# A change to a kernel

A Trainium2 kernel in raw Bass. Each change is traced through the code before it is run; then its result is given, and at the end why.

## The inputs

From the reference program:

~~~python
D_MODEL = 1024
BATCH = 1
SEQ = 1024
DEPTH = 2
DEC_BATCH = 8
DEC_SEQ = 16
PAST_LEN = 512
CHUNK = 64
Q_BLOCK = 128
N_A = DEPTH // 2
N_B = DEPTH - N_A
M_HEADS = 4
M_DK = D_MODEL // (2 * M_HEADS)
M_DV = D_MODEL // M_HEADS
M_QK = M_HEADS * M_DK
M_V = M_HEADS * M_DV
M_PROJ = 2 * M_QK + M_V + D_MODEL + 2 * M_HEADS
DA_HEADS = 8
DA_DH = D_MODEL // (2 * DA_HEADS)
DA_Q = DA_HEADS * 2 * DA_DH
FFN_HIDDEN = -(-8 * D_MODEL // (3 * 256)) * 256
N_BUCKETS = 32
MAX_DISTANCE = 128
EPS = 1e-6
kernel_name = 'yoco_mlstm_diffattn_stream_step'
_drawn_inputs = setup_inputs
def setup_inputs(seed: int = 0) -> dict:
    key = jax.random.key(seed)
    ks = jax.random.split(key, 32)
    nrm = lambda k, shape, s=1.0: jax.random.normal(k, shape, jnp.float32) * s
    D = D_MODEL
    b_gate = jnp.concatenate([nrm(ks[10], (N_A, M_HEADS), 0.1),
                              3.0 + 3.0 * jax.random.uniform(ks[11], (N_A, M_HEADS), jnp.float32)], axis=-1)
    return {
        'x_prompt': nrm(ks[0], (BATCH, SEQ, D)),
        'x_sample': nrm(ks[1], (DEC_BATCH, DEC_SEQ, D)),
        'state_C': nrm(ks[2], (N_A, DEC_BATCH, M_HEADS, M_DV, M_DK), 0.5),
        'state_n': nrm(ks[3], (N_A, DEC_BATCH, M_HEADS, M_DK)),
        'state_m': nrm(ks[4], (N_A, DEC_BATCH, M_HEADS)),
        'cache_k': nrm(ks[5], (DEC_BATCH, PAST_LEN, DA_HEADS, 2, DA_DH)),
        'cache_v': nrm(ks[6], (DEC_BATCH, PAST_LEN, DA_HEADS, 2 * DA_DH)),
        'norm_g': 1.0 + nrm(ks[7], (DEPTH, 4, D), 0.02),
        'mlstm_w_in': nrm(ks[8], (N_A, D, M_PROJ), D ** -0.5),
        'mlstm_b_gate': b_gate,
        'mlstm_g_head': 1.0 + nrm(ks[12], (N_A, M_HEADS, M_DV), 0.02),
        'mlstm_w_out': nrm(ks[13], (N_A, M_V, D), M_V ** -0.5),
        'kv_g': 1.0 + nrm(ks[14], (D,), 0.02),
        'kv_w': nrm(ks[15], (D, 2 * DA_Q), D ** -0.5),
        'rel_bias': nrm(ks[16], (N_BUCKETS, DA_HEADS), 0.5),
        'diff_w_q': nrm(ks[17], (N_B, D, DA_Q), D ** -0.5),
        'diff_lam_q1': nrm(ks[18], (N_B, DA_DH), 0.1),
        'diff_lam_k1': nrm(ks[19], (N_B, DA_DH), 0.1),
        'diff_lam_q2': nrm(ks[20], (N_B, DA_DH), 0.1),
        'diff_lam_k2': nrm(ks[21], (N_B, DA_DH), 0.1),
        'diff_g_head': 1.0 + nrm(ks[22], (N_B, 2 * DA_DH), 0.02),
        'diff_w_o': nrm(ks[23], (N_B, DA_Q, D), DA_Q ** -0.5),
        'ffn_w_in': nrm(ks[24], (DEPTH, D, 2 * FFN_HIDDEN), D ** -0.5),
        'ffn_w_out': nrm(ks[25], (DEPTH, FFN_HIDDEN, D), FFN_HIDDEN ** -0.5),
    }
def setup_inputs(seed=0):
    import zlib
    import numpy as np
    out = dict(_drawn_inputs(seed))
    spreads = {}
    factors = {'kv_g': 2.873, 'diff_g_head': 6.0}
    for name, (base, spread) in spreads.items():
        noise = np.random.default_rng([zlib.crc32(name.encode()), seed]).standard_normal(out[name].shape)
        drawn = base * np.exp(spread * noise) if base else spread * noise
        out[name] = __import__('jax').numpy.asarray(drawn.astype(out[name].dtype))
    for name, factor in factors.items():
        out[name] = (out[name] * factor).astype(out[name].dtype)
    return out
~~~

## The kernel

This version passes the check below. Parts that the changes do not touch are left out, as marked.

~~~python
from contextlib import ExitStack
import math
import numpy as np
import concourse.bass as bass
from concourse import mybir
F32 = mybir.dt.float32
F32R = mybir.dt.float32r
ALU = mybir.AluOpType
ACT = mybir.ActivationFunctionType
AX_X = mybir.AxisListType.X
P = 128
D = 1024
SEQ = 1024
NB = 8
SL = 16
PAST = 512
T = SEQ + NB * SL
NT = T // P
KT = D // P
TC = 384
NC = T // TC
TQ = T // 4
# ... lines 23 to 26 left out
FF = 2816
FG = FF // 256
NBUCK = 32
# ... lines 30 to 35 left out
C_ID, C_ONE, C_MP, C_MS = 0, 128, 256, 384
# ... lines 37 to 69 left out
def bucket_onehot():
    rel = np.arange(TBL) - (NEAR - 1)
    half = NBUCK // 2
# ... lines 73 to 78 left out
UNITS = {"gates": 1, "q_m": 4, "k_m": 4, "v_m": 8, "o_m": 8, "out_m": 8, "ffn0": 6 * FG,
         "q_a": 8, "k_a": 8, "v_a": 8, "out_a": 8, "ffn1": 6 * FG}
GROUPS = {"norm_in": 1, "gates": 1, "q_m": 4, "k_m": 4, "v_m": 8, "o_m": 8, "out_m": 8,
          "post0": 1, "ffn0": 12 * FG, "post1": 1, "q_a": 8, "k_a": 8, "v_a": 8,
          "out_a": 8, "post2": 1, "ffn1": 12 * FG, "post3": 1}
def starts(sizes):
    at, out = 0, {}
    for name, n in sizes.items():
        out[name] = at
        at += n
    out["end"] = at
    return out
U0 = starts(UNITS)
G0 = starts(GROUPS)
SPLITS = ["in", "out_m", "ffn0", "q_a", "kv_a", "out_a", "ffn1"]
# ... lines 94 to 103 stand in the diff
          y_prompt, y_sample, p_C, p_n, p_m, p_k, p_v, s_C, s_n, s_m, s_k, s_v):
    ctx = ExitStack()
    with ctx, nc.allow_non_contiguous_dma(reason="a few gates, stabilisers and tables of rows"):
        def sem(name):
            return ctx.enter_context(nc.semaphore(name))
        base = -(-nc.sbuf_base // 32) * 32
        FB = KT * T * 4
        def at(name, off, shape, dt=F32):
# ... lines 112 to 121 left out
        F0 = at("F0", base, [P, KT, T])
        F1 = at("F1", base + FB, [P, KT, T])
        XB = base + 2 * FB
        XHI = at("XHI", XB, [P, KT, T], F32R)
        XLO = at("XLO", XB + FB, [P, KT, T], F32R)
        keep = Region(base + 4 * FB, nc.sbuf_usable_end)
        WRAW = [keep(f"WRAW{s}", [P, 8, P]) for s in range(2)]
        WHI = [keep(f"WHI{s}", [P, 8, P], F32R) for s in range(2)]
        WLO = [keep(f"WLO{s}", [P, 8, P], F32R) for s in range(2)]
        CST = keep("CST", [P, C_N])
        GROW = keep("GROW", [81, P])
        GALL = keep("GALL", [P, 81])
        GN = GALL[:, 0:64].rearrange("p (l n k) -> p l n k", l=2, n=4)
# ... lines 135 to 137 left out
        EPSC = keep("EPSC", [P, 1])
        ZERO = keep("ZERO", [P, 8])
        BG = keep("BG", [36, 1])
        RS = keep("RS", [P, T])
        HALF = keep("HALF", [P, DH])
        VT = RS
        RT = keep("RT", [P, NT])
        W = (keep.at, nc.sbuf_usable_end)
        r = Region(*W)
        ACC = r("ACC", [P, T])
        SQ = [r(f"SQ{i}", [P, T]) for i in range(2)]
# ... lines 149 to 151 left out
        ACCX = r("ACCX", [P, T])
        SQX = [r(f"SQX{i}", [P, T]) for i in range(2)]
# ... lines 154 to 157 left out
        HHI = r("HHI", [P, 2, T], F32R)
        HLO = r("HLO", [P, 2, T], F32R)
# ... lines 160 to 176 left out
        COL = r("COL", [P, P])
# ... lines 178 to 193 left out
        QM = r("QM", [P, NB, P])
# ... lines 195 to 244 left out
        PS = ctx.enter_context(nc.psum_tensor("PS", [P, 8, 512], F32))
        def G(o):
            s = o % 2
            return PS[:, 3 * s:3 * s + 3, 0:TC]
# ... lines 249 to 252 left out
        ones = CST[:, C_ONE:C_ONE + P]
# ... lines 254 to 274 left out
        w_split = sem("w_split")
        unit_free = sem("unit_free")
        group_ready = sem("group_ready")
        group_free = [sem(f"group_free{s}") for s in range(2)]
        x_hi = sem("x_hi")
        x_split = sem("x_split")
# ... lines 281 to 287 left out
        sq_ready = sem("sq_ready")
        sq_used = sem("sq_used")
        acc_ready = sem("acc_ready")
        rt_ready = sem("rt_ready")
        rs_ready = sem("rs_ready")
        res_mul = sem("res_mul")
        pre_sum = sem("pre_sum")
        pre_rt = sem("pre_rt")
# ... lines 296 to 302 stand in the diff
        gate_act = sem("gate_act")
        nt_tr = sem("nt_tr")
# ... lines 305 to 309 left out
        hh_ready = sem("hh_ready")
        h_ready = sem("h_ready")
        def bc(ap, n):
            return bass.AP(ap.tensor, ap.offset, [list(x) for x in ap.ap] + [[0, n]])
# ... lines 314 to 321 stand in the diff
        B_KN, B_R, B_S, B_NUM, B_SMALL = 6, 2, 3, 4, 7
        X_N, X_COL, X_CTN = 64, 128, 256
# ... lines 324 to 368 left out
        CI, CA, CM, CW = 0, 32, 64, 96
# ... lines 370 to 761 left out
        def low_plain(dve, low, which):
            src, n = (F0, 1) if which == "m" else (F1, 5)
# ... lines 764 to 832 left out
            return P1[n % 2] if j else P0[n % 3]
        def table_sp(sp):
# ... lines 835 to 841 stand in the diff
                for h in range(4):
                    for j in range(2):
                        p0 = 32 * h + SL * j
                        sp.dma_start(BS[p0:p0 + SL, hg, :], bass.AP(TB.tensor, (4 * hg + h) * TBL + P - SL, [[1, SL], [1, 144]])
                                     ).then_inc(at_const, 16)
            for n, v in enumerate((lam_q1, lam_k1, lam_q2, lam_k2)):
                sp.dma_start(LQ[:, n, :], bass.AP(v.tensor, v.offset, [[0, P], [1, 64]])).then_inc(at_const, 16)
        def attention_sp(sp):
            sp.wait_ge(nsv_sent, VSTORED)
# ... lines 851 to 905 left out
        def attention_pe(pe):
# ... lines 907 to 929 left out
            def out_half(c):
                i, half = c // 2, c % 2
# ... lines 932 to 998 left out
            def s_scores(m):
# ... lines 1000 to 1004 left out
                for h in range(4):
                    r0 = 32 * h
                    pe.matmul(PS[r0:r0 + 32, 4, :], QZ[:, b, 4 * hg + h, :], KTS[:, h, :], start=True, stop=True,
                              tile_position=(0, r0))
# ... lines 1009 to 1264 left out
        def store_y_pe(pe):
            def turn(n):
# ... lines 1267 to 1276 left out
                dst = y_pair(kind, i)
# ... lines 1278 to 1326 left out
        def _(sp):
# ... lines 1328 to 1339 left out
            def load(par, u, src):
                sp.wait_ge(w_split, u + 1)
                dst = WRAW[par][:, :, :]
                if src.shape[1] == 2:
                    dst = dst.rearrange("p (k m) c -> p k (m c)", k=2)
# ... lines 1345 to 1349 left out
            def columns(name, view, col0=0):
                u0 = U0[name]
# ... lines 1352 to 1354 left out
            def ffn(name):
                layer, u0 = FFN_L[name], U0[name]
                fi = f_in[:, layer]
                fo = f_out[:, layer]
                par = [(u0 + 1 + n) % 2 for n in range(2)]
                load(u0 % 2, u0, fi[:, :, 0:P])
                def group(g, last):
                    u = u0 + 1 + 6 * g
                    load(par[0], u, fi[:, :, bass.ds(FF + 256 * g, P)])
                    load(par[1], u + 1, fi[:, :, bass.ds(P + 256 * g, P)])
                    load(par[0], u + 2, fi[:, :, bass.ds(FF + P + 256 * g, P)])
                    k = 3
                    if not last:
                        load(par[1], u + 3, fi[:, :, bass.ds(256 + 256 * g, P)])
                        k = 4
                    for j in range(2):
                        src = fo[:, bass.ds(g, 1), :, j * 512:(j + 1) * 512]
                        load(par[(k + j) % 2], u + k + j, src.rearrange("p a k m -> p (a k) m"))
                with sp.Fori(0, FG - 1) as g:
                    group(g, False)
                group(FG - 1, True)
# ... lines 1376 to 1394 left out
        def _(pool):
# ... lines 1396 to 1404 left out
            def split(par, u, landed):
# ... lines 1406 to 1411 left out
            def pair(first, i):
                for j in range(2):
                    par = (first + j) % 2
# ... lines 1415 to 1440 left out
            single(U0["ffn1"] + 1)
            pool.wait_ge(f1_dead, 2)
            pool.memset(F1[:, :, :], 0.0).then_inc(f1_zero, 1)
            run(U0["ffn1"] + 2, 64)
# ... lines 1445 to 1454 stand in the diff
                if signals is None:
                    signals = first
                for c in range(NC):
                    mm = pe.matmul(out[:, c, :], wh, rhs_hi[:, chunk(c)], start=first, stop=False)
                    if signals and c == 0:
                        mm.then_inc(unit_free, 1)
                for c in range(NC):
                    pe.matmul(out[:, c, :], wh, rhs_lo[:, chunk(c)], start=False, stop=False)
                for c in range(NC):
                    mm = pe.matmul(out[:, c, :], wl, rhs_hi[:, chunk(c)], start=False, stop=last)
                return mm
            def unit_in(u, upar, o0, ostep, i, split=None, between=None):
                pe.wait_ge(w_split, u + 3)
# ... lines 1468 to 1508 stand in the diff
                for j in range(2):
                    mm = pe.matmul(PS[:, 6 + j, 0:TQ], ones[32 * j:32 * j + 1, :], RQ[32 * j:32 * j + 1, :], start=True, stop=True)
                mm.then_inc(pre_bc, 1)
            def spread_last(norm):
                n = PRES.index(norm)
                pe.wait_ge(pre_cp, 2 * n + 1)
# ... lines 1515 to 1521 stand in the diff
                    for j in range(first, 2):
# ... lines 1523 to 1530 stand in the diff
                    pe.wait_ge(group_free[par], o // 2 + 2 + i)
                    pe.wait_ge(nt_cp, 2 * (first + n) + 1 + 2 * 2 * i)
# ... lines 1533 to 1535 left out
                def turn_last(n, i):
                    pe.wait_ge(nt_cp, 2 * (first + n) + 2 + 2 * 2 * i)
                    pe.transpose(PS[:, 6, 0:P], vt[:, tile(NT - 1)], ident).then_inc(nt_tr, 1)
                def unit(j, i, turns, split=None):
# ... lines 1540 to 1545 left out
                    unit_in(u0 + j + 2 * i, (u0 + j) % 2, o, 2, i, split, between).then_inc(group_ready, 1)
                unit(0, 0, False, split)
                unit(1, 0, True)
                with pe.Fori(1, UNITS[name] // 2) as i:
                    unit(0, i, True)
                    unit(1, i, True)
# ... lines 1552 to 1573 stand in the diff
                    for k in range(first, n):
                        unit_in(u + k, par[k % 2], o0 + 1 + k, 12, g).then_inc(group_ready, 1)
                    for j in range(2):
                        upar = par[(n + j) % 2]
                        pe.wait_ge(w_split, u + n + j + 3)
                        order = [(m, k) for m in range(4) for k in range(2)]
                        if last and j == 0:
# ... lines 1581 to 1591 stand in the diff
                with pe.Fori(1, FG - 1) as g:
                    group(g, False)
                group(FG - 1, True)
# ... lines 1595 to 1613 left out
            for t in range(NT):
                mm = pe.matmul(G(G0["norm_in"])[:, t // 3, (t % 3) * P:(t % 3 + 1) * P], bc(RT[:, t], P), ident, start=True, stop=True)
                if t == 0:
                    mm.then_inc(unit_free, 1)
            mm.then_inc(group_ready, 1)
            first_two(0, G0["gates"], 0)
            linear("q_m", begun=1)
            linear("k_m")
# ... lines 1622 to 1671 stand in the diff
                act.activation(RQ[:, :], PS[:, 7, 0:TQ], ACT.Ln, bias=EPSC[:, 0:1], scale=1.0 / D)
                act.drain()
# ... lines 1674 to 1692 stand in the diff
            def evacuate(name, dst, fn=ACT.Copy, scale=1.0):
                o0, n = G0[name], GROUPS[name]
                with act.Fori(0, n // 2) as i:
                    for j in range(2):
                        act.wait_ge(group_ready, o0 + j + 1 + 2 * i)
                        out = dst[:, bass.ds(j + 2 * i, 1), :].rearrange("p a (c t) -> p (a c) t", c=NC)
                        act.activation(out, G(o0 + j), fn, scale=scale).then_inc(group_free[(o0 + j) % 2], 1)
# ... lines 1700 to 1717 left out
            def ffn(name):
                l = FFN_L[name]
                def gate(n):
                    act.wait_ge(sg_raw, n)
                    act.activation(SG[:, :, :], SG[:, :, :], ACT.Silu)
                    act.drain().then_inc(sg_ready, 1)
                def hidden(t, n):
                    act.wait_ge(hf_ready, n + 1)
                    act.activation(HHI[:, t, :].rearrange("p (c t) -> p c t", c=NC), HF[:, :, :], ACT.Copy).then_inc(hh_ready, 1)
                h0 = 2 * FG * l
                gate(1 + h0)
                def group(g, last):
                    hidden(0, h0 + 1 + 2 * g)
                    gate(h0 + 2 + 2 * g)
                    hidden(1, h0 + 2 + 2 * g)
                    if not last:
                        gate(h0 + 3 + 2 * g)
                with act.Fori(0, FG - 1) as g:
                    group(g, False)
                group(FG - 1, True)
            def load_x(i):
                src = xp[:, i, :] if i < NT - 1 else xs
# ... lines 1740 to 1753 left out
            act.dma_start(XS, F0[:, :, :]).then_inc(x_saved, 16)
            act.wait_ge(w_split, 2)
            act.activation(RT[:, :], RT[:, :], ACT.Ln, bias=EPSC[:, 0:1], scale=1.0 / D)
            act.drain()
            act.activation(RT[:, :], RT[:, :], ACT.Exp, scale=-0.5).then_inc(rt_ready, 1)
            act.wait_ge(group_ready, G0["norm_in"] + 1)
            act.activation(RS[:, :].rearrange("p (c t) -> p c t", c=NC), G(G0["norm_in"]), ACT.Copy
                           ).then_inc(group_free[G0["norm_in"] % 2], 1)
            act.drain().then_inc(rs_ready, 1)
# ... lines 1763 to 1769 stand in the diff
            act.activation(BR[:, :], LF[:, :], ACT.Abs)
            act.drain()
            act.activation(BR[:, :], BR[:, :], ACT.Exp, scale=-1.0)
            act.drain()
            act.activation(BR[:, :], BR[:, :], ACT.Ln, bias=CST[0:MH, C_ONE:C_ONE + 1]).then_inc(gate_act, 1)
# ... lines 1775 to 1777 left out
            act.activation(ROWS[0:MH, :], LF[:, :], ACT.Exp).then_inc(gate_act, 1)
            act.wait_ge(gate_dve, 3)
            act.activation(ROWS[64:64 + MH, :], BR[:, :], ACT.Exp, scale=-1.0)
            act.activation(ROWS[96:96 + MH, :], LF[:, :], ACT.Exp).then_inc(gate_act, 1)
            act.dma_start(p_m.rearrange("a b h -> h (a b)"), BR[:, SEQ - 1:SEQ]).then_inc(m_out, 16)
            act.dma_start(s_m.rearrange("a b h -> h (a b)"), BR[:, SEQ + SL - 1::SL]).then_inc(m_out, 16)
            evacuate("k_m", F1[:, 4:8, :], scale=DK ** -0.5)
            values("v_m", NSV, vsc[:, 0:NT - 1, :], vsc[:, NT - 1, :], 0)
            act.wait_ge(x_saved, 16)
            evacuate("o_m", F0, ACT.Sigmoid)
# ... lines 1788 to 1819 stand in the diff
        def _(dve):
            def add_squares(name, k, acc, sq):
                if k == 0 or k == KT - 1:
                    return
                dve.wait_ge(sq_ready, squares_ready(name, k))
                dve.drain()
                if k == 1:
                    dve.tensor_tensor(acc[:, :], sq[0][:, :], sq[1][:, :], ALU.add).then_inc(sq_used, 2)
                else:
# ... lines 1829 to 1838 stand in the diff
                    dve.drain()
                    dve.scalar_tensor_tensor(XN[k % 2][:, :], F0[:, k, :], gain(k), RS[:, :], ALU.mult,
                                             ALU.mult).then_inc(xn_ready, 1)
                    if k:
# ... lines 1843 to 1860 stand in the diff
                    for j in range(2):
                        dve.wait_ge(group_ready, o0 + j + 1 + 2 * i)
                        out = F1[:, bass.ds(j + 2 * i, 1), :].rearrange("p a (c t) -> p (a c) t", c=NC)
                        dve.scalar_tensor_tensor(out, G(o0 + j), 0.125, RS[:, :].rearrange("p (c t) -> p c t", c=NC), ALU.mult,
                                                 ALU.mult).then_inc(group_free[(o0 + j) % 2], 1)
# ... lines 1866 to 1877 left out
            def ffn(name):
# ... lines 1879 to 1897 left out
                def group(g, last):
# ... lines 1899 to 1902 left out
                    if not last:
                        gate(o0 + 4, g, 12)
                    n = 3 if last else 4
# ... lines 1906 to 1914 stand in the diff
                            add_squares(POSTS[1 + 2 * l], m - 1, ACCX, SQX)
                gate(o0, 0, 0)
                scaled_gate(h0 + 1)
                with dve.Fori(0, FG - 1) as g:
# ... lines 1919 to 1970 left out
            for sample in (False, True):
                n = SL if sample else P
                v = by_chunk(RR, sample)
                dve.tensor_tensor(by_chunk(LF, sample), by_chunk(IG, sample), bc(v[:, :, n - 1], n), ALU.subtract)
            dve.drain().then_inc(gate_dve, 1)
            mlstm_dve(dve)
            low_plain(dve, low, "m")
# ... lines 1978 to 1990 stand in the diff
                low_gain(4, k, lambda k: GKV[:, k:k + 1])
            dve.wait_ge(x_saved, 32)
            evacuate_values("k_a", UNITS["v_m"], F0)
            evacuate_values("v_a", UNITS["v_m"] + UNITS["k_a"])
            attention_dve(dve)
            low_plain(dve, low, "a")
# ... lines 1997 to 2004 stand in the diff
            store_y_dve(dve)
_INS = ['x_prompt', 'x_sample', 'state_C', 'state_n', 'state_m', 'cache_k', 'cache_v', 'norm_g', 'mlstm_w_in',
# ... lines 2007 to 2027 left out
~~~

## The check

Each version is built for the chip and then run in the instruction-level simulator with its race detector on. The run must end, and the outputs must be finite and agree with the reference within bounds. A version can fail by a data race, a semaphore race, a deadlock, NaN or inf, wrong values, a read of memory that it has not written, or a refusal by the build. The simulator fills memory that was never written with NaN and refuses most reads of bytes that still belong to an earlier tile.

## Change 1, to the kernel above

~~~diff
--- before.py
+++ after.py
@@ -94,10 +94,16 @@
 POSTS = ["post0", "post1", "post2", "post3"]
 PRES = ["pre0", "pre1", "pre2"]
 NORMS = ["norm_in", "post0", "pre0", "post1", "pre1", "post2", "pre2", "post3"]
-def squares_ready(name, k):
-    return KT * (NORMS.index(name) - 1) + k + 1
-def squares_used(name, k):
-    return (KT - 1) * (NORMS.index(name) - 1) + k + 1
+NCK = NC * KT
+SQ_AT = starts({n: NCK if n in PRES else KT if n == "post3" else KT - 1 + NC for n in POSTS[:1] + [
+    m for p in zip(PRES, POSTS[1:]) for m in p]})
+USED_AT = starts({n: NCK - 1 if n in PRES else KT - 1 for n in list(SQ_AT)[:-1]})
+X_AT = starts({n: NCK if n in ("ffn0", "q_a", "ffn1") else KT for n in SPLITS})
+RS_AT = starts({n: 2 if n in POSTS else 1 for n in NORMS})
+def squares_ready(name, n):
+    return SQ_AT[name] + n + 1
+def squares_used(name, n):
+    return USED_AT[name] + n + 1
 def build(nc, x_prompt, x_sample, state_C, state_n, state_m, cache_k, cache_v, norm_g, mlstm_w_in,
           mlstm_b_gate, mlstm_g_head, mlstm_w_out, kv_g, kv_w, rel_bias, diff_w_q, lam_q1, lam_k1,
           lam_q2, lam_k2, diff_g_head, diff_w_o, ffn_w_in, ffn_w_out, consts, resets, onehot,
@@ -296,7 +302,10 @@
         pre_bc = sem("pre_bc")
         pre_cp = sem("pre_cp")
         sg_raw = sem("sg_raw")
-        res_ready = [sem("res_even"), sem("res_odd")]
+        res_ready = sem("res_ready")
+        last_part = sem("last_part")
+        post_part = sem("post_part")
+        f1_part = sem("f1_part")
         f1_dead = sem("f1_dead")
         f1_zero = sem("f1_zero")
         gate_dve = sem("gate_dve")
@@ -314,8 +323,10 @@
         def rep(ap, n):
             a = [list(x) for x in ap.ap]
             return bass.AP(ap.tensor, ap.offset, [a[0], [0, n]] + a[1:])
-        def updated(eng, n, k):
-            eng.wait_ge(res_ready[k % 2], n * KT // 2 + k // 2 + 1)
+        def updated(eng, name, step):
+            eng.wait_ge(res_ready, NCK * PRES.index(name) + step + 1)
+        def chunk(c):
+            return slice(c * TC, (c + 1) * TC)
         FFN_L = {"ffn0": 0, "ffn1": 1}
         def tile(i):
             return slice(i * P, (i + 1) * P)
@@ -835,7 +846,7 @@
             sp.wait_ge(tb_cp, 1)
             sp.dma_start(TB, TBS[:, :]).then_inc(tb_out, 16)
         def tables_sp(sp):
-            sp.wait_ge(x_split, 5 * KT)
+            sp.wait_ge(x_split, X_AT["out_a"])
             sp.wait_ge(tb_out, 16)
             sp.dma_start(RAWB[:, :, :], bass.AP(TB.tensor, 0, [[1, P], [TBL, DH], [1, NEAR]])).then_inc(at_const, 16)
             for hg in range(2):
@@ -1445,10 +1456,18 @@
             store_y_pool(pool)
         @blocks.tensor
         def _(pe):
-            def chunk(c):
-                return slice(c * TC, (c + 1) * TC)
             def free_wait(o0, step, i):
                 pe.wait_ge(group_free[o0 % 2], o0 // 2 + 1 + (step // 2) * i)
+            def three_late(out, par, kt, m, rhs_hi, rhs_lo, low_ready):
+                wh = WHI[par][:, kt, m:m + P]
+                wl = WLO[par][:, kt, m:m + P]
+                for w in (wh, wl):
+                    for c in range(NC):
+                        pe.matmul(out[:, c, :], w, rhs_hi[:, chunk(c)], start=False, stop=False)
+                pe.wait_ge(h_ready, low_ready)
+                for c in range(NC):
+                    mm = pe.matmul(out[:, c, :], wh, rhs_lo[:, chunk(c)], start=False, stop=True)
+                return mm
             def three(out, par, kt, m, rhs_hi, rhs_lo, first, last, signals=None):
                 wh = WHI[par][:, kt, m:m + P]
                 wl = WLO[par][:, kt, m:m + P]
@@ -1468,41 +1487,71 @@
                 free_wait(o0, ostep, i)
                 for k in range(KT):
                     if split is not None:
-                        pe.wait_ge(x_split, KT * split + k + 1)
+                        pe.wait_ge(x_split, X_AT[SPLITS[split]] + k + 1)
                     if between is not None:
                         between(k)
                     mm = three(G(o0), upar, k, 0, XHI[:, k, :], XLO[:, k, :], k == 0, k == KT - 1)
                 return mm
-            def first_two(u, o, split, norm=None):
+            def first_two(u, o, split):
                 pe.wait_ge(w_split, u + 4)
                 free_wait(o, 0, 0)
                 free_wait(o + 1, 0, 0)
                 lag = 3
                 for step in range(KT + lag):
-                    if norm is not None and step == KT + lag - 1:
-                        spread_root(norm)
                     for j, k in ((0, step), (1, step - lag)):
                         if not 0 <= k < KT:
                             continue
                         if j == 0:
-                            pe.wait_ge(x_split, KT * split + k + 1)
+                            pe.wait_ge(x_split, X_AT[SPLITS[split]] + k + 1)
                         mm = three(G(o + j), (u + j) % 2, k, 0, XHI[:, k, :], XLO[:, k, :], k == 0, k == KT - 1,
                                    j == 1 and step == KT)
                         if k == KT - 1:
                             mm.then_inc(group_ready, 1)
-                    if norm is not None and step < KT:
+            def three_part(out, par, kt, m, rhs_hi, rhs_lo, c, first, last, signals=False):
+                wh = WHI[par][:, kt, m:m + P]
+                wl = WLO[par][:, kt, m:m + P]
+                mm = pe.matmul(out[:, c, :], wh, rhs_hi[:, chunk(c)], start=first, stop=False)
+                if signals:
+                    mm.then_inc(unit_free, 1)
+                pe.matmul(out[:, c, :], wh, rhs_lo[:, chunk(c)], start=False, stop=False)
+                return pe.matmul(out[:, c, :], wl, rhs_hi[:, chunk(c)], start=False, stop=last)
+            def first_two_parts(u, o, split, norm, post):
+                pe.wait_ge(w_split, u + 4)
+                free_wait(o, 0, 0)
+                lag = 2
+                for step in range(NCK + lag):
+                    for j, n in ((0, step), (1, step - lag)):
+                        if not 0 <= n < NCK:
+                            continue
+                        c, k = divmod(n, KT)
+                        if j == 0:
+                            pe.wait_ge(x_split, X_AT[SPLITS[split]] + n + 1)
+                        elif n == 0:
+                            pe.wait_ge(rs_ready, RS_AT[post] + 1)
+                        elif n == KT:
+                            free_wait(o + 1, 0, 0)
+                        mm = three_part(G(o + j), (u + j) % 2, k, 0, XHI[:, k, :], XLO[:, k, :], c, k == 0, k == KT - 1,
+                                        j == 1 and step == NCK)
+                        if n == NCK - 1:
+                            mm.then_inc(group_ready, 1)
+                    if 1 <= step < NCK:
+                        token_sums(norm, step - 1)
+                    if step == NCK - 1:
                         token_sums(norm, step)
-                if norm is not None:
-                    spread_last(norm)
-            def token_sums(norm, k):
+                spread_root(norm)
+                spread_last(norm)
+            def token_sums(norm, step):
                 n = PRES.index(norm)
-                pe.wait_ge(sq_ready, squares_ready(norm, k))
-                if k == 0 and n:
+                c, k = divmod(step, KT)
+                pe.wait_ge(sq_ready, squares_ready(norm, step))
+                if step == 0 and n:
                     pe.wait_ge(pre_cp, 2 * n)
+                q = TC // 4
                 for j in range(4):
-                    mm = pe.matmul(PS[32 * j:32 * j + 32, 7, 0:TQ], ones[:, 0:32], SQ[k % 2][:, TQ * j:TQ * (j + 1)],
+                    mm = pe.matmul(PS[32 * j:32 * j + 32, 7, q * c:q * (c + 1)], ones[:, 0:32],
+                                   SQ[k % 2][:, TC * c + q * j:TC * c + q * (j + 1)],
                                    start=k == 0, stop=k == KT - 1, tile_position=(0, 32 * j))
-                mm.then_inc(sq_used if k < KT - 1 else pre_sum, 1)
+                mm.then_inc(sq_used if step < NCK - 1 else pre_sum, 1)
             def spread_root(norm):
                 n = PRES.index(norm)
                 pe.wait_ge(pre_rt, n + 1)
@@ -1515,7 +1564,17 @@
                 for j in range(2, 4):
                     mm = pe.matmul(PS[:, 4 + j, 0:TQ], ones[32 * j:32 * j + 1, :], RQ[32 * j:32 * j + 1, :], start=True, stop=True)
                 mm.then_inc(pre_bc, 1)
-            def linear(name, split=None, begun=0):
+            def last_unit(u, o, post, acc, sq):
+                pe.wait_ge(w_split, u + 3)
+                free_wait(o, 0, 0)
+                for c in range(NC):
+                    for k in range(KT):
+                        if c and k == KT // 2:
+                            norm_sum(post, c - 1, acc, sq)
+                        mm = three_part(G(o), u % 2, k, 0, XHI[:, k, :], XLO[:, k, :], c, k == 0, k == KT - 1, c == k == 0)
+                    mm.then_inc(last_part if c < NC - 1 else group_ready, 1)
+                norm_sum(post, NC - 1, acc, sq)
+            def linear(name, split=None, begun=0, post=None):
                 u0, o0 = U0[name], G0[name]
                 n = UNITS[name]
                 def two(i, first, split):
@@ -1523,8 +1582,12 @@
                         unit_in(u0 + j + 2 * i, (u0 + j) % 2, o0 + j, 2, i, split if j == 0 else None).then_inc(group_ready, 1)
                 if begun < 2:
                     two(0, begun, split)
-                with pe.Fori(1, n // 2) as i:
+                with pe.Fori(1, n // 2 - (post is not None)) as i:
                     two(i, 0, None)
+                if post is not None:
+                    i = n // 2 - 1
+                    unit_in(u0 + 2 * i, u0 % 2, o0, 2, i).then_inc(group_ready, 1)
+                    last_unit(u0 + n - 1, o0 + n - 1, post, ACC, SQ[1])
             def values(name, first, split=None, vt=VT):
                 u0, o0 = U0[name], G0[name]
                 def turn(par, o, n, i):
@@ -1552,22 +1615,26 @@
                 n = UNITS[name] - 1
                 turn((o0 + n) % 2, o0 + n, n, 0)
                 turn_last(n, 0)
-            def norm_sum(name, acc, sq):
+            def norm_sum(name, c, acc, sq):
                 o = G0[name]
-                free_wait(o, 0, 0)
-                pe.wait_ge(acc_ready, POSTS.index(name) + 1)
-                for c in range(NC):
-                    mm = pe.matmul(G(o)[:, c, :], ones, acc[:, chunk(c)], start=True, stop=False)
-                    if c == 0:
-                        mm.then_inc(unit_free, 1)
-                pe.wait_ge(sq_ready, squares_ready(name, KT - 1))
-                for c in range(NC):
-                    mm = pe.matmul(G(o)[:, c, :], ones, sq[:, chunk(c)], start=False, stop=True)
-                mm.then_inc(group_ready, 1)
-            def ffn(name, split, norm):
+                if c == 0:
+                    free_wait(o, 0, 0)
+                    pe.wait_ge(acc_ready, POSTS.index(name) + 1)
+                mm = pe.matmul(G(o)[:, c, :], ones, acc[:, chunk(c)], start=True, stop=False)
+                if c == NC - 1:
+                    mm.then_inc(unit_free, 1)
+                pe.wait_ge(sq_ready, squares_ready(name, KT - 1 + c))
+                mm = pe.matmul(G(o)[:, c, :], ones, sq[:, chunk(c)], start=False, stop=True)
+                mm.then_inc(post_part if c < NC - 1 else group_ready, 1)
+            def ffn(name, split, norm, post):
                 u0, o0 = U0[name], G0[name]
-                first_two(u0, o0, split, norm)
+                first_two_parts(u0, o0, split, norm, post)
                 par = [(u0 + 1 + n) % 2 for n in range(2)]
+                def last_block(out, upar, m):
+                    for c in range(NC):
+                        for k in range(2):
+                            mm = three_part(out, upar, 4 * k + m, 0, HHI[:, k, :], HLO[:, k, :], c, k == 0, k == 1)
+                        mm.then_inc(last_part if c < NC - 1 else group_ready, 1)
                 def group(g, last, first=0):
                     u = u0 + 1 + 6 * g
                     n = 3 if last else 4
@@ -1581,11 +1648,22 @@
                             order = [(0, 0), (1, 0), (0, 1), (1, 1)] + order[4:]
                         for at, (m, k) in enumerate(order):
                             o = o0 + 1 + n + 4 * j + m
-                            if j == 0 and (m, k) in ((0, 0), (0, 1)):
+                            late = last and j == 0 and (m, k) == (0, 1)
+                            if late:
+                                pe.wait_ge(hh_ready, 2 * g + (1 + k + 2 * FG * FFN_L[name]))
+                            elif j == 0 and (m, k) in ((0, 0), (0, 1)):
                                 pe.wait_ge(h_ready, 2 * g + (1 + k + 2 * FG * FFN_L[name]))
                             if k == 0:
                                 free_wait(o, 12, g)
-                            mm = three(G(o), upar, 4 * k + m, 0, HHI[:, k, :], HLO[:, k, :], k == 0, k == 1, at == 0)
+                            if last and name == "ffn0" and j == 1 and m == 3:
+                                if k == 0:
+                                    last_block(G(o), upar, m)
+                                continue
+                            if late:
+                                mm = three_late(G(o), upar, 4 * k + m, 0, HHI[:, k, :], HLO[:, k, :],
+                                                2 * g + (1 + k + 2 * FG * FFN_L[name]))
+                            else:
+                                mm = three(G(o), upar, 4 * k + m, 0, HHI[:, k, :], HLO[:, k, :], k == 0, k == 1, at == 0)
                             if k == 1:
                                 mm.then_inc(group_ready, 1)
                 group(0, False, 1)
@@ -1622,50 +1700,120 @@
             values("v_m", 0)
             linear("o_m")
             mlstm_pe(pe)
-            linear("out_m", 1)
-            norm_sum("post0", ACC, SQ[1])
-            ffn("ffn0", 2, "pre0")
-            norm_sum("post1", ACCX, SQX[1])
-            first_two(U0["q_a"], G0["q_a"], 3, "pre1")
+            linear("out_m", 1, post="post0")
+            ffn("ffn0", 2, "pre0", "post0")
+            for c in range(NC):
+                norm_sum("post1", c, ACCX, SQX[1])
+            first_two_parts(U0["q_a"], G0["q_a"], 3, "pre1", "post1")
             linear("q_a", begun=2)
             values("k_a", UNITS["v_m"], 4, VTA)
             values("v_a", UNITS["v_m"] + UNITS["k_a"], None, VTA)
             attention_pe(pe)
-            linear("out_a", 5)
-            norm_sum("post2", ACC, SQ[1])
-            ffn("ffn1", 6, "pre2")
+            linear("out_a", 5, post="post2")
+            ffn("ffn1", 6, "pre2", "post2")
             store_y_pe(pe)
         @blocks.scalar
         def _(act):
-            def squares(name, src, ready=None, sq=SQ, gain=None):
-                for k in range(KT):
-                    if ready is not None:
-                        ready(k)
+            def squares(name, src, ready, sq, n=KT, gain=None):
+                for k in range(n):
+                    ready(k)
                     if squares_used(name, k - 2) > 0:
                         act.wait_ge(sq_used, squares_used(name, k - 2))
                     act.activation(sq[k % 2][:, :], src[:, k, :], ACT.Square).then_inc(sq_ready, 1)
                     if gain is not None:
                         act.activation(src[:, k, :], src[:, k, :], ACT.Copy, scale=gain(k)).then_inc(y_gain, 1)
-            def root(name):
-                o, n = G0[name], NORMS.index(name)
-                act.wait_ge(group_ready, o + 1)
-                act.activation(RS[:, :].rearrange("p (c t) -> p c t", c=NC), G(o), ACT.Ln, bias=EPSC[:, 0:1],
-                               scale=1.0 / D).then_inc(group_free[o % 2], 1)
+            def root_table():
+                act.activation(RT[:, 0:1], EPSC[:, :], ACT.Ln, bias=EPSC[:, 0:1])
+            def root(name, part):
+                o, n = G0[name], POSTS.index(name)
+                if part == 0:
+                    act.wait_ge(post_part, 2 * n + 1)
+                    src, dst = G(o)[:, 0:1, :], RS[:, 0:TC]
+                else:
+                    act.wait_ge(group_ready, o + 1)
+                    src, dst = G(o)[:, 1:NC, :], RS[:, TC:T]
+                a = act.activation(dst.rearrange("p (c t) -> p c t", t=TC), src, ACT.Ln, bias=EPSC[:, 0:1], scale=1.0 / D)
+                if part:
+                    a.then_inc(group_free[o % 2], 1)
                 act.drain()
-                act.activation(RS[:, :], RS[:, :], ACT.Exp, scale=-0.5).then_inc(rs_ready, 1)
+                act.activation(dst, dst, ACT.Exp, scale=-0.5).then_inc(rs_ready, 1)
             def evacuate_squares(name, norm):
                 o0 = G0[name]
-                def two(i):
-                    for j in range(2):
+                def two(i, n=2):
+                    for j in range(n):
                         act.wait_ge(group_ready, o0 + j + 1 + 2 * i)
-                        if not isinstance(i, int):
+                        if not (isinstance(i, int) and i == 0):
                             act.wait_ge(sq_used, squares_used(norm, j - 2) + 2 * i)
                         act.activation(SQ[j][:, :].rearrange("p (c t) -> p c t", c=NC), G(o0 + j), ACT.Square).then_inc(sq_ready, 1)
                         out = F1[:, bass.ds(j + 2 * i, 1), :].rearrange("p a (c t) -> p (a c) t", c=NC)
                         act.activation(out, G(o0 + j), ACT.Copy).then_inc(group_free[(o0 + j) % 2], 1)
                 two(0)
-                with act.Fori(1, GROUPS[name] // 2) as i:
+                with act.Fori(1, GROUPS[name] // 2 - 1) as i:
                     two(i)
+                two(GROUPS[name] // 2 - 1, 1)
+            def last_group(name, norm, c):
+                o = G0[name] + KT - 1
+                if c == 0:
+                    act.wait_ge(sq_used, squares_used(norm, KT - 3))
+                if c < NC - 1:
+                    act.wait_ge(last_part, 2 * POSTS.index(norm) + c + 1)
+                else:
+                    act.wait_ge(group_ready, o + 1)
+                act.activation(SQ[1][:, chunk(c)], G(o)[:, c, :], ACT.Square).then_inc(sq_ready, 1)
+                a = act.activation(F1[:, KT - 1, chunk(c)], G(o)[:, c, :], ACT.Copy)
+                if c == NC - 1:
+                    a.then_inc(group_free[o % 2], 1)
+            def after_linear(name, post, pre, gain):
+                evacuate_squares(name, post)
+                last_group(name, post, 0)
+                root_table()
+                root(post, 0)
+                last_group(name, post, 1)
+                high_part(pre, 0, gain)
+                last_group(name, post, 2)
+                square_part(pre, 0)
+                rest_of_norm(post, pre, gain)
+            def after_ffn(post, pre, gain):
+                def ready(k):
+                    o = G0[post] - KT + k
+                    act.wait_ge(group_free[o % 2], o // 2 + 2)
+                squares(post, F1, ready, SQX, KT - 1)
+                for c in range(NC):
+                    if c == 0:
+                        act.wait_ge(sq_used, squares_used(post, KT - 3))
+                    if c < NC - 1:
+                        act.wait_ge(f1_part, c + 1)
+                    else:
+                        ready(KT - 1)
+                    act.activation(SQX[1][:, chunk(c)], F1[:, KT - 1, chunk(c)], ACT.Square).then_inc(sq_ready, 1)
+                root_table()
+                root(post, 0)
+                high_part(pre, 0, gain)
+                square_part(pre, 0)
+                rest_of_norm(post, pre, gain)
+            def high_part(name, step, gain):
+                c, k = divmod(step, KT)
+                updated(act, name, step)
+                act.activation(XHI[:, k, chunk(c)], F0[:, k, chunk(c)], ACT.Copy, scale=gain(k)).then_inc(x_hi, 1)
+            def square_part(name, step):
+                c, k = divmod(step, KT)
+                if k >= 2:
+                    act.wait_ge(sq_used, squares_used(name, step - 2))
+                elif c == 0:
+                    act.wait_ge(sq_used, USED_AT[name])
+                act.activation(SQ[k % 2][:, chunk(c)], F0[:, k, chunk(c)], ACT.Square).then_inc(sq_ready, 1)
+            def rest_of_norm(post, pre, gain):
+                for step in (1, 2):
+                    high_part(pre, step, gain)
+                    square_part(pre, step)
+                high_part(pre, 3, gain)
+                root(post, 1)
+                for step in range(4, NCK):
+                    high_part(pre, step, gain)
+                    square_part(pre, step - 1)
+                square_part(pre, NCK - 1)
+                root_table()
+                pre_root(pre)
             def pre_root(name):
                 n = PRES.index(name)
                 act.wait_ge(pre_sum, n + 1)
@@ -1674,19 +1822,15 @@
                 act.activation(RQ[:, :], RQ[:, :], ACT.Exp, scale=-0.5).then_inc(pre_rt, 1)
                 for half in range(2):
                     act.wait_ge(pre_bc, 2 * n + half + 1)
-                    act.activation(RS[:, 2 * TQ * half:2 * TQ * (half + 1)].rearrange("p (b t) -> p b t", b=2), PS[:, 6:8, 0:TQ],
-                                   ACT.Copy).then_inc(pre_cp, 1)
+                    for b in range(2):
+                        j = 2 * half + b
+                        a = act.activation(RS[:, :].rearrange("p (c j t) -> p c j t", c=NC, j=4)[:, :, j, :],
+                                           PS[:, 6 + b, 0:TQ].rearrange("p (c t) -> p c t", c=NC), ACT.Copy)
+                    a.then_inc(pre_cp, 1)
                 act.drain().then_inc(rs_ready, 1)
             def high_gain(gain):
                 for k in range(KT):
                     act.activation(XHI[:, k, :], F0[:, k, :], ACT.Copy, scale=gain(k)).then_inc(x_hi, 1)
-            def high_squares(name, gain):
-                for k in range(KT):
-                    updated(act, PRES.index(name), k)
-                    act.activation(XHI[:, k, :], F0[:, k, :], ACT.Copy, scale=gain(k)).then_inc(x_hi, 1)
-                    if squares_used(name, k - 2) > 0:
-                        act.wait_ge(sq_used, squares_used(name, k - 2))
-                    act.activation(SQ[k % 2][:, :], F0[:, k, :], ACT.Square).then_inc(sq_ready, 1)
             def high(src):
                 for k in range(KT):
                     act.activation(XHI[:, k, :], src[:, k, :], ACT.Copy).then_inc(x_hi, 1)
@@ -1763,7 +1907,7 @@
             for k in range(KT):
                 act.wait_ge(xn_ready, k + 1)
                 act.activation(XHI[:, k, :], XN[k % 2][:, :], ACT.Copy).then_inc(x_hi, 1)
-            act.wait_ge(x_split, KT)
+            act.wait_ge(x_split, X_AT["out_m"])
             act.dma_start(RR[:, :], resets).then_inc(m_out, 16)
             act.dma_start(M0[:, 9:9 + NB], state_m.rearrange("a b h -> h (a b)")).then_inc(m_out, 16)
             act.wait_ge(gate_dve, 1)
@@ -1788,32 +1932,23 @@
             act.wait_ge(m_out, 64)
             mlstm_act(act)
             high_plain(act, high, "m")
-            act.wait_ge(x_split, 2 * KT)
+            act.wait_ge(x_split, X_AT["ffn0"])
             act.dma_start(F0[:, :, :], XS).then_inc(x_back, 16)
-            evacuate_squares("out_m", "post0")
-            root("post0")
-            high_squares("pre0", lambda k: GN[:, 0, 2, k:k + 1])
-            pre_root("pre0")
+            after_linear("out_m", "post0", "pre0", lambda k: GN[:, 0, 2, k:k + 1])
             ffn("ffn0")
-            squares("post1", F1, lambda k: act.wait_ge(group_free[(G0["post1"] - KT + k) % 2], (G0["post1"] - KT + k) // 2 + 2), SQX)
-            root("post1")
-            high_squares("pre1", lambda k: GN[:, 1, 0, k:k + 1])
+            after_ffn("post1", "pre1", lambda k: GN[:, 1, 0, k:k + 1])
             act.dma_start(XS, F0[:, :, :]).then_inc(x_saved, 16)
-            pre_root("pre1")
             act.wait_ge(group_ready, G0["k_a"])
             high_gain(lambda k: GKV[:, k:k + 1])
             values("k_a", NSA, kp, ks, UNITS["v_m"], True)
             values("v_a", NSA, vp, vs, UNITS["v_m"] + UNITS["k_a"], True)
             attention_act(act)
             high_plain(act, high, "a")
-            act.wait_ge(x_split, 6 * KT)
+            act.wait_ge(x_split, X_AT["ffn1"])
             act.dma_start(F0[:, :, :], XS).then_inc(x_back, 16)
-            evacuate_squares("out_a", "post2")
-            root("post2")
-            high_squares("pre2", lambda k: GN[:, 1, 2, k:k + 1])
-            pre_root("pre2")
+            after_linear("out_a", "post2", "pre2", lambda k: GN[:, 1, 2, k:k + 1])
             ffn("ffn1")
-            squares("post3", F1, lambda k: act.wait_ge(group_free[(G0["post3"] - KT + k) % 2], (G0["post3"] - KT + k) // 2 + 2), SQX,
+            squares("post3", F1, lambda k: act.wait_ge(group_free[(G0["post3"] - KT + k) % 2], (G0["post3"] - KT + k) // 2 + 2), SQX, KT,
                     lambda k: GN[:, 1, 3, k:k + 1])
             store_y_act(act)
         @blocks.vector
@@ -1829,10 +1964,10 @@
                     dve.tensor_tensor(acc[:, :], acc[:, :], sq[k % 2][:, :], ALU.add).then_inc(sq_used, 1)
                 if k == KT - 2:
                     dve.drain().then_inc(acc_ready, 1)
-            def rstd(name):
-                dve.wait_ge(rs_ready, NORMS.index(name) + 1)
+            def rstd(name, part=0):
+                dve.wait_ge(rs_ready, RS_AT[name] + part + 1)
             def low(n, k, src):
-                dve.wait_ge(x_hi, KT * n + k + 1)
+                dve.wait_ge(x_hi, X_AT[SPLITS[n]] + k + 1)
                 dve.tensor_tensor(XLO[:, k, :], src, XHI[:, k, :].bitcast(F32), ALU.subtract).then_inc(x_split, 1)
             def norm_split(n, gain):
                 for k in range(KT):
@@ -1843,18 +1978,30 @@
                         low(n, k - 1, XN[(k - 1) % 2][:, :])
                 low(n, KT - 1, XN[(KT - 1) % 2][:, :])
             def low_gain(n, k, gain):
-                dve.wait_ge(x_hi, KT * n + k + 1)
+                dve.wait_ge(x_hi, X_AT[SPLITS[n]] + k + 1)
                 dve.scalar_tensor_tensor(XLO[:, k, :], F0[:, k, :], gain(k), XHI[:, k, :].bitcast(F32), ALU.mult,
                                          ALU.subtract).then_inc(x_split, 1)
-            def residual_split(n, post, pre):
+            def residual_split(n, name, post, pre):
+                def low_part(step):
+                    c, k = divmod(step, KT)
+                    dve.wait_ge(x_hi, X_AT[SPLITS[n]] + step + 1)
+                    dve.scalar_tensor_tensor(XLO[:, k, chunk(c)], F0[:, k, chunk(c)], pre(k), XHI[:, k, chunk(c)].bitcast(F32),
+                                             ALU.mult, ALU.subtract).then_inc(x_split, 1)
+                lag = 2
                 dve.drain()
-                for k in range(KT):
-                    dve.scalar_tensor_tensor(F1[:, k, :], F1[:, k, :], post(k), RS[:, :], ALU.mult, ALU.mult)
-                    if k:
-                        low_gain(n, k - 1, pre)
+                for step in range(NCK):
+                    c, k = divmod(step, KT)
+                    if step == 0:
+                        rstd(name, 0)
+                    if step == KT:
+                        rstd(name, 1)
+                    dve.scalar_tensor_tensor(F1[:, k, chunk(c)], F1[:, k, chunk(c)], post(k), RS[:, chunk(c)], ALU.mult, ALU.mult)
+                    if step >= lag:
+                        low_part(step - lag)
                     dve.drain()
-                    dve.tensor_tensor(F0[:, k, :], F0[:, k, :], F1[:, k, :], ALU.add).then_inc(res_ready[k % 2], 1)
-                low_gain(n, KT - 1, pre)
+                    dve.tensor_tensor(F0[:, k, chunk(c)], F0[:, k, chunk(c)], F1[:, k, chunk(c)], ALU.add).then_inc(res_ready, 1)
+                for step in range(NCK - lag, NCK):
+                    low_part(step)
             def evacuate_queries():
                 o0 = G0["q_a"]
                 with dve.Fori(0, GROUPS["q_a"] // 2) as i:
@@ -1906,9 +2053,18 @@
                     dve.wait_ge(f1_zero, l + 1)
                     for m in range(KT):
                         o = o0 + 1 + n + m
-                        dve.wait_ge(group_ready, o + 1 + 12 * g)
-                        f = F1[:, m, :].rearrange("p (c t) -> p c t", c=NC)
-                        dve.tensor_tensor(f, f, G(o), ALU.add).then_inc(group_free[o % 2], 1)
+                        if last and l == 0 and m == KT - 1:
+                            for c in range(NC - 1):
+                                dve.wait_ge(last_part, 2 * POSTS.index("post1") + c + 1)
+                                f = F1[:, m, chunk(c)]
+                                dve.tensor_tensor(f, f, G(o)[:, c, :], ALU.add).then_inc(f1_part, 1)
+                            dve.wait_ge(group_ready, o + 1 + 12 * g)
+                            f = F1[:, m, chunk(NC - 1)]
+                            dve.tensor_tensor(f, f, G(o)[:, NC - 1, :], ALU.add).then_inc(group_free[o % 2], 1)
+                        else:
+                            dve.wait_ge(group_ready, o + 1 + 12 * g)
+                            f = F1[:, m, :].rearrange("p (c t) -> p c t", c=NC)
+                            dve.tensor_tensor(f, f, G(o), ALU.add).then_inc(group_free[o % 2], 1)
                         if m == 1 and not last:
                             scaled_gate(h0 + 3 + 2 * g)
                         if last and m:
@@ -1978,13 +2134,11 @@
             dve.wait_ge(x_back, 16)
             for k in range(KT):
                 add_squares("post0", k, ACC, SQ)
-            rstd("post0")
-            residual_split(2, lambda k: GN[:, 0, 1, k:k + 1], lambda k: GN[:, 0, 2, k:k + 1])
+            residual_split(2, "post0", lambda k: GN[:, 0, 1, k:k + 1], lambda k: GN[:, 0, 2, k:k + 1])
             dve.drain().then_inc(f1_dead, 1)
             rstd("pre0")
             ffn("ffn0")
-            rstd("post1")
-            residual_split(3, lambda k: GN[:, 0, 3, k:k + 1], lambda k: GN[:, 1, 0, k:k + 1])
+            residual_split(3, "post1", lambda k: GN[:, 0, 3, k:k + 1], lambda k: GN[:, 1, 0, k:k + 1])
             rstd("pre1")
             evacuate_queries()
             for k in range(KT):
@@ -1997,8 +2151,7 @@
             dve.wait_ge(x_back, 32)
             for k in range(KT):
                 add_squares("post2", k, ACC, SQ)
-            rstd("post2")
-            residual_split(6, lambda k: GN[:, 1, 1, k:k + 1], lambda k: GN[:, 1, 2, k:k + 1])
+            residual_split(6, "post2", lambda k: GN[:, 1, 1, k:k + 1], lambda k: GN[:, 1, 2, k:k + 1])
             dve.drain().then_inc(f1_dead, 1)
             rstd("pre2")
             ffn("ffn1")
~~~

### Trace

1. The diff, in order.
   - Count tables `SQ_AT`, `USED_AT`, `X_AT`, `RS_AT` replace multiples of KT.
   - Semaphores `res_ready` (now single), `last_part`, `post_part`, `f1_part`.
   - `updated` and `chunk` change. `tables_sp` waits on `X_AT`.
   - PE: `three_late`, `three_part`, `first_two_parts`; `token_sums` per chunk in bank 7; `last_unit`, `norm_sum` per chunk, `last_block`.
   - ACT: `root` in two parts, `root_table` into RT, `last_group`, `after_linear`, `after_ffn`, `high_part`, `square_part`, and a new RS permutation in `pre_root`.
   - DVE: `residual_split` in 24 steps, and the last `ffn0` block by chunk.

2. Do the tables match the increments?
   - `SQ_AT`: post0 0, pre0 10, post1 34, pre1 44, post2 68, pre2 78, post3 102. post0, post1 and post2 emit 7 + 3 = 10 each, a pre 24.
   - `USED_AT`: 0, 7, 30, 37, 60, 67, 90. DVE gives 2 + 5 = 7; PE gives 23 (`step < NCK - 1`).
   - `X_AT`: 0, 8, 16, 40, 64, 72, 80. The old wait `5 * KT` becomes 72, the start of out_a.
   - `RS_AT`: norm_in 0, post0 1, pre0 3, post1 4. Two `root` calls plus one `pre_root` give 3 per pair.
   All agree.

3. Does out_m still cover eight units? PE runs `two(0)`, Fori i=1,2, then `unit_in(u0 + 6, ..., 3)` waiting o0//2+4, then `last_unit(u0 + 7)`. ACT runs `two(0)`, i=1,2, `two(3, 1)` for group 6, and `last_group` for group 7. For group 6 the `sq_used` wait is 0-2+1+6 = 5, and DVE reaches 5 after k=4, the last reader of SQ[0]. `last_group` c=0 waits 6, after k=5. SQ[1] is free.

4. Can `last_unit` and `norm_sum` block each other?
   - PE at c=1, k=4 waits for group 6 to be freed, `acc_ready`, and `sq_ready` 8. ACT gives 8 after `last_part` 1, which PE signalled at the end of c=0. DVE gives `acc_ready` after k=6.
   - ACT then waits `post_part` 1, given here; `last_part` 2 follows at the end of c=1. No cycle.
   - The post group has the other parity from group 7. `root` part 0 reads bank c=0 while PE moves to banks 1 and 2, and `last_group` reads a finished bank. No same-bank pair is open.

5. Does `high_part(pre, 0)` overwrite XHI that `last_unit` still reads? It follows `last_group(…, 1)`, hence `last_part` 2: PE has finished c=0 and c=1. It writes XHI[:, 0, 0:384], read only in c=0. DVE's low part writes XLO chunk 0 after `x_hi`. Step 1 comes after `last_group` 2 and `group_ready`, so c=2 is finished before any further XHI write. Closed.

6. F1 against DVE: DVE scales chunk 0 after `rs_ready` part 0, which ACT increments behind its copy of F1[:, 7, chunk 0] and a drain. Chunks 1 and 2 wait for `rstd(name, 1)` at step 8, which follows `last_group` 2. No byte is shared early.

7. SQ reuse in the pre norm: steps 0 and 1 wait for `USED_AT`, covering DVE's reads. PE's reads of SQ[1] are not counted there. Chunk 0 is closed by `post_part` in `root(post, 0)`. SQ[1] chunk 1 is first written at step 9, after `root(post, 1)` waited for `group_ready`. For k<2 with c>0 no wait stands, but those columns are fresh in this norm. For k>=2, step-2 is awaited.

8. The pipeline of three engines, step 2: ACT `square_part(2)` waits for `token_sums(0)`, at PE step 1, needing `x_split` for step 1. DVE `low_part(1)` runs in its step 3 and needs ACT's high part 1, already given. Middle, step s: ACT has done high s+1, so DVE finished step s+1 and with it `low_part(s-1)`; PE can run step s-1 and token sum s-2. Tail: DVE drains `low_part(22)` and `(23)` after high 23, and PE runs token sums 22 and 23 at step 23. Nothing circular.

9. PE's second group lies on the post group's banks. At n=0 it waits `RS_AT[post] + 1`: bank 0 was read by Ln before the drain and Exp. At n=8 `free_wait(o + 1)` waits for part 1's release. ACT reaches `root(post, 1)` after high part 3, independent of PE step 10. Holds.

10. Bank 7: c writes columns 96c to 96c+96 of each quadrant, with start at k==0. The Trainium skill's PSUM page says start clears bits over bank × quadrant, not data; chunk c-1 is finished by then, so its sums survive. Token 384c+96j+t lies at quadrant j, column 96c+t. `pre_root` writes RS viewed `(c j t)` with j=4 from `(c t)`: the same map. `pre_cp` sits on the second copy, and ACT is strict FIFO per that skill's tensor page.

11. `unit_free`: `norm_sum` moves it to c == 2, after every matmul of the last unit. `last_unit` signals once at c=k=0, `first_two_parts` at step 24, when unit u has ended at step 23. The total is unchanged, and the weight slot is not released early.

12. The ffn0 tail: order (0,0),(1,0),(0,1),(1,1). `three_late` needs HHI (`hh_ready`) and then HLO (`h_ready`) at the same count. `last_block` gives `last_part` 3 and 4, and DVE waits 2*1+c+1 = 3, 4; post2 waits 5, 6. DVE gives `f1_part` 1, 2, and `group_free` with chunk 2, which `ready(7)` awaits. `unit_free` at `at == 0` is untouched.

13. ACCX and SQX may alias XHI or SQ; their placing lines are left out. Before `root(post, 1)` only chunk-0 columns are written. If the alias is row-aligned, those bytes were read before `post_part`; the printed lines do not decide more. Most of `store_y` is also left out.

14. `root_table` writes RT[:, 0:1]. PE's last printed use of RT was in norm_in, well before. Input and bias are EPSC, so Ln gets a positive value. `act.dma_start(XS, F0)` now follows `pre_root`, after all 24 `updated` waits; DVE's `x_saved` 32 still orders the overwrite of F0.

15. No fault follows from the printed lines. The riskiest new access is the XHI chunk-0 write while `last_unit` still runs, closed by `act.wait_ge(last_part, ...)` for c=1. The residual doubt lies in the unprinted aliasing. The forecast is that the version passes.

Verdict before the run: it passes the check (chance of passing: 80 in 100).

### Result

The version passed the check. It also gave the right result on a Trainium2 chip.

## Why change 1 passed

A near version failed with a data race:

~~~text
RaceCondition: Single-core race (core 0)
WRITE(SQ1_70) without proper synchronization with prior op READ(SQ1_70) which is PE instruction #3114, but this WRITE is only synchronized with PE instructions through #3112.
Prior Instruction I-3926 :  PE Matmult wait:S[sq_ready]>=10 out=[dt.float32@PS_set+1024:[[4096, 128], [1, 384]]] in=[dt.float32@SQ1_70_set+768:[[1152, 128], [1, 384]], dt.float32@CST_59_set+128:[[1362, 128], [1, 128]]] start_tensor_calc=False stop_tensor_calc=True tile_size=(128, 128) tile_position=(0, 0)  update:S[group_ready]++1
[cut]
~~~

From that version to this one:

~~~diff
--- before.py
+++ after.py
@@ -1551,5 +1551,5 @@
                     mm = pe.matmul(PS[32 * j:32 * j + 32, 7, q * c:q * (c + 1)], ones[:, 0:32],
                                    SQ[k % 2][:, TC * c + q * j:TC * c + q * (j + 1)],
-                                   start=step == 0, stop=k == KT - 1, tile_position=(0, 32 * j))
+                                   start=k == 0, stop=k == KT - 1, tile_position=(0, 32 * j))
                 mm.then_inc(sq_used if step < NCK - 1 else pre_sum, 1)
             def spread_root(norm):
@@ -1771,6 +1771,6 @@
                 last_group(name, post, 1)
                 high_part(pre, 0, gain)
+                last_group(name, post, 2)
                 square_part(pre, 0)
-                last_group(name, post, 2)
                 rest_of_norm(post, pre, gain)
             def after_ffn(post, pre, gain):
~~~

The riskiest point is `sq_ready`, one counter shared by the post-norm squares and the following pre-norm squares. In `norm_sum`, `pe.wait_ge(sq_ready, squares_ready(name, KT - 1 + c))` gives for post0, c=2: 0+9+1 = 10. That value means "the last chunk of `SQ[1]` is written" only if `last_group(name, post, 2)` makes the tenth increment. Here `last_group(name, post, 2)` stands before `square_part(pre, 0)`, so c=0, 1, 2 give 8, 9, 10 and the pre norm starts at 11, as `SQ_AT` says.

The near version issued `square_part(pre, 0)` first. Its square into `SQ[0]` made the count 10, and PE could read `SQ[1]` columns 768 to 1151 before ACT wrote them. The message fits: the PE read waits `S[sq_ready]>=10`, starts at `SQ1_70_set+768`, has 384 columns and increments `group_ready`. The unordered write is likely the Square in `last_group(name, post, 2)`. Its `group_ready` wait likely reaches #3112, the last matmul of `last_unit`, while the read in `norm_sum` is #3114.

The rule comes from the code and the message: where one engine's compute instructions make all the increments, as ACT's do on `sq_ready`, a counting wait protects the writes whose increments, in issue order, make up the count waited for; a write that increments later is not covered. How the near version would behave on the chip is not run.

The trace in hindsight. Steps 3 to 9 carry the pass, but the deciding order was not tested. Step 2 found the totals 10 and 24, and step 4 checked `sq_ready` 8; none asked which write makes 10. Step 7 covered later overwrites of `SQ`, not the first write of chunk 2.

Step 8 has a small error: "DVE drains `low_part(22)` and `(23)` after high 23". `low_part(22)` waits for `X_AT[SPLITS[n]] + 23`, which is high part 22; only `low_part(23)` needs high part 23.

Step 13 rests on left-out placement lines. The pass shows no aliasing race in the simulated run, and the separate chip run gave right results.

To carry over. When ACT work for two norms is interleaved on one counting semaphore, list its increments in issue order and match each PE wait value to the exact buffer chunk it guards; matching totals are not enough.
